# A change to a kernel

A Trainium2 kernel in raw Bass. Each change is traced through the code before it is run; then its result is given, and at the end why.

## The inputs

From the reference program:

~~~python
D_MODEL = 1024
BATCH = 1
SEQ = 256
DEPTH = 1
HEAD_DIM = 64
MOBA_HEADS = 8
MOBA_WIDTH = MOBA_HEADS * HEAD_DIM
MOBA_BLOCK = 256
MOBA_TOPK = 3
MOBA_Q_CHUNK = 16
DIFF_HEADS = 4
DIFF_QK_DIM = HEAD_DIM
DIFF_V_DIM = 2 * HEAD_DIM
DIFF_WIDTH = DIFF_HEADS * DIFF_V_DIM
MIX_WIDTH = MOBA_WIDTH + DIFF_WIDTH
IN_SPLITS = (MOBA_WIDTH, MOBA_WIDTH, MOBA_WIDTH,
             DIFF_HEADS * 2 * DIFF_QK_DIM, DIFF_HEADS * 2 * DIFF_QK_DIM, DIFF_WIDTH)
IN_COLS = sum(IN_SPLITS)
ATTN_Q_BLOCK = 128
ROPE_THETA = 10000.0
EPS = 1e-6
NEG_INF = -1e30
PEER_HEADS = 8
PEER_NKEYS = 128
PEER_EXPERTS = PEER_NKEYS * PEER_NKEYS
PEER_DK = 256
PEER_HALF = PEER_DK // 2
PEER_TOPK = 16
PEER_TOK_CHUNK = 128
MEM_LEN = 256
N_BRANCH = 3
MIX_W = D_MODEL // 2
CONV_K = 3
SB_HEADS = 8
SB_HEAD_DIM = MIX_W // SB_HEADS
SB_BLOCK = 128
RET_HEADS = 4
RET_HEAD_DIM = MIX_W // RET_HEADS
RET_CHUNK = 128
XA_HEADS = 4
XA_HEAD_DIM = D_MODEL // XA_HEADS
D_FF = 4 * D_MODEL
ROPE_BASE = 10000.0
def setup_inputs(seed=0):
    out = dict(first_inputs(seed))
    for name, value in second_inputs(seed + 1).items():
        if name != "x":
            out[name + "_2"] = value
    return out
def setup_inputs(seed=0):
    import zlib
    import numpy as np
    out = dict(_drawn_inputs(seed))
    spreads = {}
    factors = {'attn_norm': 3.49,
     'q_norm_moba': 6.968,
     'k_norm_moba': 8.0,
     'q_norm_diff': 8.0,
     'k_norm_diff': 8.0,
     'lambda_k1': 183.936,
     'lambda_q2': 7.039,
     'lambda_k2': 8.0,
     'moba_out_gain': 7.491,
     'diff_out_gain': 8.0,
     'ffn_norm': 8.0,
     'norm_mix_g_2': 3.257,
     'b_gate_2': 8.0,
     'conv_b_2': 7.764,
     'ret_norm_g_2': 8.0,
     'norm_xa_g_2': 8.0,
     'norm_mem_g_2': 8.0,
     'norm_mlp_g_2': 16.607,
     'final_g_2': 21.632,
     'lambda_q1': 64.0}
    for name, (base, spread) in spreads.items():
        noise = np.random.default_rng([zlib.crc32(name.encode()), seed]).standard_normal(out[name].shape)
        drawn = base * np.exp(spread * noise) if base else spread * noise
        out[name] = __import__('jax').numpy.asarray(drawn.astype(out[name].dtype))
    for name, factor in factors.items():
        out[name] = (out[name] * factor).astype(out[name].dtype)
    return out
~~~

## The kernel

This version passes the check below. Parts that the changes do not touch are left out, as marked.

~~~python
from contextlib import ExitStack
import numpy as np
import concourse.bass as bass
from concourse import mybir
F32 = mybir.dt.float32
F32R = mybir.dt.float32r
U32 = mybir.dt.uint32
ALU = mybir.AluOpType
ACT = mybir.ActivationFunctionType
AX = mybir.AxisListType.X
P = 128
D = 1024
KT = D // P
T = 256
TT = T // P
# ... lines 16 to 18 left out
RING = 4
CHUNK = 1024
SC = 384
# ... lines 22 to 30 stand in the diff
    FIRST[_name] = N_CHUNKS
    N_CHUNKS += _n
# ... lines 33 to 48 left out
for _name, _n in [("cos", 256), ("sin", 256), ("decay", 4 * SC), ("mask", SC), ("tri", 128), ("ones", 128)]:
    C3[_name] = (_c, _n)
# ... lines 51 to 58 stand in the diff
        order.append((key, chunk))
    def norm(name):
        for g in range(4):
            add((name, "hT", g))
    def natural(name, n_cols, kc, first):
        for n in range(n_cols):
            for t in range(TT):
                add((name, n, t), first + (n + 1) * kc - 1)
    def transposed(name, n, first):
        for c in range(n):
# ... lines 69 to 78 stand in the diff
        if 3 <= step < 15:
# ... lines 80 to 85 stand in the diff
    norm("ffn")
    transposed("query", 8, FIRST["query"])
# ... lines 88 to 120 left out
    for g in range(2):
        add(("sbT", g))
    for n in range(3):
        for c in range(2):
# ... lines 125 to 133 stand in the diff
        add(("xs", h))
# ... lines 135 to 142 left out
    for n, (key, chunk) in enumerate(order):
        last = chunk if chunk is not None else passed.get(n, last)
        results += chunk is None
        table[key] = (n, chunk, results, last)
# ... lines 147 to 155 stand in the diff
            keys += [(name, g) for g in range(2 if name in ("reT", "sbT") else 4)]
    return {key: i + 1 for i, key in enumerate(keys)}
def build(nc, x_in, mem_in, stream, sub_keys, c1_in, c2_in, c3_in, fg_in, out):
    at = plan()
    with ExitStack() as ctx:
        sems = {}
        def S(name):
            if name not in sems:
                sems[name] = ctx.enter_context(nc.semaphore(name))
            return sems[name]
        start = -(-nc.sbuf_base // 32) * 32
        place = [0]
        def tensor_at(name, shape, dtype, off):
            return nc.alloc_sbuf_tensor_at(name, [P] + shape, dtype, offset=start + 4 * off)
        def tensor(name, shape, dtype=F32):
            off = place[0]
            place[0] += -(-int(np.prod(shape)) // 8) * 8
            assert start + 4 * place[0] <= nc.sbuf_usable_end
            return tensor_at(name, shape, dtype, off)
# ... lines 175 to 177 left out
        hT_at = place[0]
        hT_hi = tensor("hT_hi", [KT, T], F32R)
        hT_lo = tensor("hT_lo", [KT, T], F32R)
# ... lines 181 to 190 stand in the diff
        hid_hl = tensor_at("hidden_hl", [2, 32, T], F32R, arena_at + 16384)
        banks = [ctx.enter_context(nc.psum_tensor(f"bank{b}", [P, 512], F32)) for b in range(8)]
        slot_loaded = [S(f"slot_loaded{s}") for s in range(RING)]
        bank_evacuated = [S(f"bank_evacuated{b}") for b in range(8)]
        chunk_done, result_done = S("chunk_done"), S("result_done")
        def A(off, n):
            return arena[:, off:off + n]
        def Wk(off, n):
            return A(EARLY_CHUNKS * T + off, n)
        def con(name):
            o, n = C1[name]
            return c1[:, o:o + n]
        used = [0]
        def stats(n):
            used[0] += n
            assert used[0] <= 512
            return stat[:, used[0] - n:used[0]]
        def tiles(ap, t=TT):
            return ap.rearrange("p (t n) -> p t n", t=t)
# ... lines 210 to 214 left out
        xn = tiles(A(0, 2048))
# ... lines 216 to 222 left out
        pT = A(22784, 12 * SC).rearrange("p (m n) -> p m n", m=12)
# ... lines 224 to 229 stand in the diff
        lam = stats(8)
        o_ss, o_rs = stats(24), stats(24)
        ghead = stats(8)
        scores = Wk(0, 4096).rearrange("p (t j n) -> p t j n", t=TT, j=16)
# ... lines 234 to 241 stand in the diff
        half_u = Wk(2560, 512).bitcast(U32).rearrange("p (w t n) -> p w t n", w=2, t=TT)
        half_f = Wk(3072, 512).rearrange("p (w t n) -> p w t n", w=2, t=TT)
        slots = Wk(3584, 512)
# ... lines 245 to 253 stand in the diff
        yT = A(2048, 2048).rearrange("p (k t) -> p k t", k=KT)
# ... lines 255 to 266 left out
        merge = A(0, 2048).rearrange("p (k t) -> p k t", k=KT)
        c3_parts = [(11264, 0, 512), (16896, 512, 1920), (31616, 2432, 256)]
        o_c3 = {k: A(a + o - first, n) for k, (o, n) in C3.items()
# ... lines 270 to 277 stand in the diff
        xp = A(14336, 2048).rearrange("p (h t n) -> p h t n", h=4, t=TT)
        xpT = A(16384, 2048).rearrange("p (h m t) -> p h m t", h=4, m=2)
        xmax, xsum, xrec = stats(8), stats(8), stats(8)
# ... lines 281 to 289 left out
        def take(eng, key):
            n, chunk, results, _ = at[key]
            if chunk is None:
                eng.wait_ge(result_done, results)
            else:
                eng.wait_ge(chunk_done, chunk + 1)
# ... lines 296 to 298 left out
        def wait_evacuated(eng, key):
            n = at[key][0]
            eng.wait_ge(bank_evacuated[n % 8], n // 8 + 1)
        class Own:
            def __init__(self, eng, name):
                self.eng, self.sem, self.n = eng, S(name), 0
            def mark(self, ins):
                ins.then_inc(self.sem, 1)
# ... lines 307 to 314 left out
        def nat_keys(name):
            if name == "y":
                return [(("y", t, half), t, slice(512 * half, 512 * half + 512))
                        for t in range(TT) for half in range(2)]
# ... lines 319 to 324 stand in the diff
            for t in range(TT):
                sp.dma_start(xs[:, t, :], x_in[:, t, :]).then_inc(S(f"x_loaded{t}"), 16)
# ... lines 327 to 332 stand in the diff
                    sp.dma_start(ring[:, s, :], stream[it * RING + s]).then_inc(slot_loaded[s], 16)
            for t in range(TT):
                sp.wait_ge(S("y_ready"), t + 1)
                sp.dma_start(out[t], y_out[:, t, :]).then_inc(S("stored"), 16)
            sp.wait_ge(S("stored"), 16 * TT)
        @block.tensor
        def _(pe):
# ... lines 340 to 347 left out
            def natural(name, kc, n, lhs, first):
                out_t = [open_bank(pe, (name, n, t)) for t in range(TT)]
                for i in range(kc):
                    c = first + n * kc + i
                    wait_weight(c)
                    for t in range(TT):
                        for kk in range(2):
                            k = 2 * i + kk
                            mm = product(out_t[t][:, :], [part[:, t * P:(t + 1) * P] for part in lhs(k)],
                                         weight(c, slice(kk * 512, (kk + 1) * 512)), k == 0, k == 2 * kc - 1)
                    mm.then_inc(chunk_done, 1)
            def transposed_into(out_, c):
                for k in range(KT):
                    mm = product(out_, weight(c, slice(k * P, (k + 1) * P)), h_(k), k == 0, k == KT - 1)
                mm.then_inc(chunk_done, 1)
            def transposed(name, pair):
                bank = open_bank(pe, (name, pair))
                for j in range(2):
                    c = FIRST[name] + 2 * pair + j
                    wait_weight(c)
                    transposed_into(bank[:, j * T:(j + 1) * T], c)
# ... lines 369 to 373 left out
            def norm(name, src):
                pe.wait_ge(S("xn_ready"), 2 * (seq[name] + 1))
                for g in range(4):
                    turn((name, "hT", g), [src[:, t, k * P:(k + 1) * P]
                                           for k in (2 * g, 2 * g + 1) for t in range(TT)])
            def wait_norm(name):
                for g in range(4):
                    wait_evacuated(pe, (name, "hT", g))
            def h_(k):
                return hT[k]
            pe.wait_ge(S("c1_loaded"), 16)
            norm("attn", xn)
# ... lines 386 to 391 stand in the diff
                    turn(("qkT", g, half), [proj1[g][:, t, p * P:(p + 1) * P]
# ... lines 393 to 415 left out
                  .then_inc(result_done, 1)
# ... lines 417 to 423 stand in the diff
                if 3 <= step < 15:
                    turn_probs(step - 3)
                if step >= 4:
                    u = step - 4
# ... lines 428 to 433 stand in the diff
            for g in range(4):
                wait_evacuated(pe, ("mixT", g))
# ... lines 436 to 438 left out
            wait_norm("ffn")
# ... lines 440 to 442 left out
            for c in range(8):
                wait_evacuated(pe, ("query", c))
# ... lines 445 to 454 left out
            def down_four(it):
                for s in range(RING):
                    pe.wait_ge(S("lo_made"), it * RING + (FIRST["down"] + s + 1))
                    if not (isinstance(it, int) and it == 0):
                        pe.wait_ge(S("gelu_done"), it * RING + (s - RING + 1))
                    transposed_into(banks[s][:, 0:T], s)
            down_four(0)
            with pe.Fori(1, EARLY_CHUNKS // RING) as it:
                down_four(it)
            pe.wait_ge(S("slots_ready"), 1)
            turn(("slotT", 0), [slot_i[:, w, t, :] for w in range(2) for t in range(TT)])
            turn(("slotT", 1), [gates[:, t, :] for t in range(TT)])
            with pe.Fori(EARLY_CHUNKS // RING, EXPERT_CHUNKS // RING) as it:
                down_four(it)
            pe.wait_ge(S("gelu_done"), EXPERT_CHUNKS)
# ... lines 470 to 477 stand in the diff
                        mm = pe.matmul(banks[b][:, i * P:(i + 1) * P], onehotA[:, b, i, :], onehotB[:, b, i, :],
                                       start=True, stop=True)
                    mm.then_inc(S("gate_mats"), 1)
# ... lines 481 to 484 left out
            def up_four(it, first=False, last=False):
                for s in range(RING):
                    pe.wait_ge(S("lo_made"), it * RING + (FIRST["up"] + s + 1))
# ... lines 488 to 491 left out
                    mm.then_inc(chunk_done, 1)
# ... lines 493 to 497 left out
            pe.wait_ge(S("yT_ready"), KT)
# ... lines 499 to 559 left out
            pe.wait_ge(S("ret_ready"), 1)
# ... lines 561 to 567 left out
            for n in range(3):
                if n:
                    for g in range(2):
                        wait_evacuated(pe, (("sbT", "reT")[n - 1], g))
                for c in range(2):
                    for half in range(2):
# ... lines 574 to 581 left out
                        mm.then_inc(chunk_done, 1)
# ... lines 583 to 601 stand in the diff
                    for kk in range(2):
# ... lines 603 to 611 stand in the diff
                wait_evacuated(pe, ("xpT", h))
                bank = open_bank(pe, ("xo_h", h))
# ... lines 614 to 619 left out
            for h in range(4):
                wait_evacuated(pe, ("xo_h", h))
# ... lines 622 to 624 left out
            wait_norm("mlp")
# ... lines 626 to 631 left out
        def _(act):
            own = Own(act, "act_own")
            made = [0]
            def hi_parts(last):
                while made[0] <= min(last, N_CHUNKS - 1):
                    c = made[0]
                    act.wait_ge(slot_loaded[c % RING], 16 * (c // RING + 1))
                    if c >= RING:
                        act.wait_ge(chunk_done, c - RING + 1)
                    nc.scalar.activation(w_hi[:, c % RING, :], ring[:, c % RING, :], ACT.Copy)\
                      .then_inc(S("hi_made"), 1)
                    made[0] += 1
            def hi_before(key):
                hi_parts(at[key][3] + RING - 1)
            def copy_out(key, dst, scale=1.0, n=512, last=True, src=None):
                hi_before(key)
                bank = take(act, key)
                ins = nc.scalar.activation(dst, bank[:, 0:n] if src is None else src(bank), ACT.Copy, scale=scale)
                if last:
                    ins.then_inc(evac_sem(key), 1)
            def split_hi(key, dsts, gains=None):
                hi_before(key)
                bank = take(act, key)
                for i, dst in enumerate(dsts):
                    ins = nc.scalar.activation(dst[0], bank[:, i * T:(i + 1) * T], ACT.Copy,
                                               scale=1.0 if gains is None else gains[i])
                ins.then_inc(S("split_hi"), 1)
            def sumsq(name, src, junk):
                if name in BEFORE:
                    hi_parts(LAST[BEFORE[name]] + RING - 1)
                for t in range(TT):
                    if name == "attn":
                        act.wait_ge(S(f"x_loaded{t}"), 16)
                    if name in ADDED:
                        for key, tile, _ in nat_keys(ADDED[name]):
                            if tile == t:
                                wait_evacuated(act, key)
                    nc.scalar.activation(junk[:, t, :], src[:, t, :], ACT.Square,
                                         accum_out=ss[name][:, t:t + 1]).then_inc(S("sumsq"), 1)
            def norm_out(name, gcol):
                for g in range(4):
                    ks = (2 * g, 2 * g + 1)
# ... lines 674 to 683 stand in the diff
                    bank = take(act, ("w_in", n, t))
                    if n < 4:
# ... lines 686 to 691 stand in the diff
            def exps(m):
                act.wait_ge(S("maxes"), m + 1)
                nc.scalar.activation(pm[:, m, 0:P], pm[:, m, 0:P], ACT.Exp, bias=nmax[:, 2 * m:2 * m + 1],
# ... lines 695 to 716 stand in the diff
            for t in range(TT):
# ... lines 718 to 720 left out
            def high_four(it, first, gelu):
                for s in range(RING):
                    act.wait_ge(slot_loaded[s], it * 16 + 16 * (first // RING + 2))
                    act.wait_ge(chunk_done, it * RING + (first + s + 1))
                    nc.scalar.activation(w_hi[:, s, :], ring[:, s, :], ACT.Copy).then_inc(S("hi_made"), 1)
                    if gelu:
                        nc.scalar.activation(arena[:, bass.ds(it * (RING * T) + s * T, T)], banks[s][:, 0:T],
                                             ACT.Gelu).then_inc(S("gelu_done"), 1)
            with act.Fori(0, EARLY_CHUNKS // RING) as it:
                high_four(it, FIRST["down"], True)
# ... lines 731 to 740 stand in the diff
            hi_parts(LAST["up"] + RING - 1)
            act.wait_ge(chunk_done, FIRST["up"] + EXPERT_CHUNKS)
            for k in range(0, KT, 2):
                nc.scalar.activation(yT[:, k, :], banks[k][:, 0:T], ACT.Copy).then_inc(S("yT_ready"), 1)
# ... lines 745 to 756 left out
            for q in range(2):
# ... lines 758 to 760 left out
                nc.scalar.activation(e, e, ACT.Ln, bias=1.0).then_inc(S("log_ready"), 1)
            for c in range(6):
                copy_out(("in_conv", c), cv[:, c // 2, 2 * (c % 2):2 * (c % 2) + 2, :])
            def sigmoid_gate(c):
                hi_before(("in_gate", c))
                bank = take(act, ("in_gate", c))
                for i in range(2):
                    j = 2 * c + i
                    ins = nc.scalar.activation(gate[:, j // KT, j % KT, :], bank[:, i * T:(i + 1) * T], ACT.Sigmoid,
                                               bias=con("b_gate")[:, j:j + 1])
                ins.then_inc(evac_sem(("in_gate", c)), 1)
# ... lines 772 to 775 left out
            for h in range(4):
                copy_out(("ro", h), o_ret[:, :, h * P:(h + 1) * P], n=2 * P,
                         src=lambda bank: tiles(bank[:, 0:2 * P]))
# ... lines 779 to 782 left out
                sigmoid_gate(c)
# ... lines 784 to 791 stand in the diff
                         [con("g_ret")[:, k:k + 1] for k in ks])
# ... lines 793 to 806 stand in the diff
                copy_out(("xq", c), xqT[:, 2 * c:2 * c + 2, :])
            for h in range(4):
# ... lines 809 to 811 left out
                for t in range(TT):
                    i = 2 * h + t
                    ins = nc.scalar.activation(xp[:, h, t, :], bank[:, t * T:(t + 1) * T], ACT.Exp,
                                               bias=xmax[:, i:i + 1], scale=1.0 / 16, accum_out=xsum[:, i:i + 1])
                ins.then_inc(evac_sem(("xs", h)), 1)
# ... lines 817 to 822 left out
            for c in range(16):
# ... lines 824 to 828 left out
                nc.scalar.activation(hid_hl[:, 0, 2 * c:2 * c + 2, :],
                                     relu[c % 4].rearrange("p (j t) -> p j t", j=2), ACT.Square)\
                  .then_inc(evac_sem(("mlp_up", c)), 1)
            sumsq("final", xs, xn2)
        @block.gpsimd
        def _(pool):
# ... lines 835 to 839 left out
            def norm(name):
                pool.wait_ge(S("sumsq"), 2 * (seq[name] + 1))
                rsqrt(rstd[name], ss[name], 1.0 / D, S("rstd"))
# ... lines 843 to 847 left out
            def lo_parts(last):
                last = min(last, N_CHUNKS - 1)
                while made[0] <= last:
                    loops = (last + 1 - made[0]) // RING
                    if made[0] % RING == 0 and loops > 1:
                        with pool.Fori(made[0] // RING, made[0] // RING + loops) as it:
                            for s in range(RING):
                                lo_part(s, it * RING + s)
                        made[0] += RING * loops
                    else:
# ... lines 858 to 903 stand in the diff
        def _(dve):
            own = Own(dve, "dve_own")
            v = nc.vector
            def split_lo(key, dsts, gains=None):
                bank = take(dve, key)
                dve.wait_ge(S("split_hi"), split_at[key])
                for i, dst in enumerate(dsts):
                    b = bank[:, i * T:(i + 1) * T]
                    if gains is None:
                        ins = v.tensor_tensor(dst[1], b, dst[0].bitcast(F32), ALU.subtract)
                    else:
                        ins = v.scalar_tensor_tensor(dst[1], b, gains[i], dst[0].bitcast(F32), ALU.mult, ALU.subtract)
                ins.then_inc(evac_sem(key), 1)
            def norm(name, src, dst, gcol):
                dve.wait_ge(S("rstd"), seq[name] + 1)
                for t in range(TT):
                    v.tensor_scalar(dst[:, t, :], src[:, t, :], rstd[name][:, t:t + 1], None, ALU.mult)\
                     .then_inc(S("xn_ready"), 1)
                for g in range(4):
                    ks = (2 * g, 2 * g + 1)
                    split_lo((name, "hT", g), [hT[k] for k in ks], [gcol[:, k:k + 1] for k in ks])
            def residual(keys):
                for key, t, cols in keys:
                    bank = take(dve, key)
                    v.tensor_tensor(xs[:, t, cols], xs[:, t, cols], bank[:, :], ALU.add)\
# ... lines 929 to 934 stand in the diff
            own.link(v.tensor_tensor(t1[:, 64:128], lams[:, 2, :], lams[:, 3, :], ALU.mult))
# ... lines 936 to 949 left out
            dve.wait_ge(S("c1_loaded"), 16)
            own.mark(v.tensor_copy(ghead[:, 0:4], con("g_heads")[:, 0:4]))
# ... lines 952 to 958 stand in the diff
            for g in range(4):
# ... lines 960 to 963 left out
                for t in range(TT):
                    wait_evacuated(dve, ("w_in", g, t))
# ... lines 966 to 970 left out
                for t in range(TT):
# ... lines 972 to 978 left out
                    for a, b in ((0, 32), (32, 0)):
                        own.mark(v.tensor_tensor(o2[:, :, :, a:a + 32], qt[:, :, :, b:b + 32],
                                                 sg[:, :, a:a + 32].unsqueeze(1).to_broadcast([P, nh, w, 32]),
# ... lines 982 to 987 stand in the diff
                    for m in maps_of(step):
# ... lines 989 to 995 left out
                if 1 <= step < 13:
# ... lines 997 to 1001 left out
                    if u >= 8:
# ... lines 1003 to 1008 left out
                        for t, cols in ((0, slice(0, P)), (1, slice(P, SC))):
                            ins = v.scalar_tensor_tensor(pm[:, a, cols], pm[:, a + 1, cols],
# ... lines 1011 to 1097 left out
            for g in range(2):
                wait_evacuated(dve, ("slotT", g))
# ... lines 1100 to 1110 stand in the diff
                v.tensor_tensor(s4, s4, banks[b][:, :].rearrange("p (t j) -> p j t", t=4), ALU.mult)\
                 .then_inc(S("gated"), 1)
            dve.wait_ge(chunk_done, LAST["down"] + 1)
# ... lines 1114 to 1123 left out
            def split_four(it):
                for s in range(RING):
                    if not (isinstance(it, int) and it == 0):
                        dve.wait_ge(chunk_done, it * RING + (FIRST["up"] + s - RING + 1))
# ... lines 1128 to 1134 left out
            dve.wait_ge(chunk_done, FIRST["up"] + EXPERT_CHUNKS)
# ... lines 1136 to 1212 left out
            v.tensor_tensor(o_ret, o_ret, rg, ALU.mult).then_inc(S("ret_ready"), 1)
# ... lines 1214 to 1223 left out
            for n in range(3):
                for c in range(2):
                    for half in range(2):
# ... lines 1227 to 1231 left out
                        if n == 0:
                            wait_evacuated(dve, ("in_gate", (n * KT + k) // 2))
                            v.tensor_tensor(merge[:, k:k + 2, :], bank[:, :].rearrange("p (k t) -> p k t", k=2), g2,
                                            ALU.mult).then_inc(evac_sem(key), 1)
                        else:
                            wait_evacuated(dve, ("in_gate", (n * KT + k) // 2))
# ... lines 1238 to 1242 left out
                        if n == 2:
                            own.sync()
                            own.link(v.tensor_copy(hT_hi[:, k:k + 2, :], merge[:, k:k + 2, :]))
# ... lines 1246 to 1252 stand in the diff
                own.link(v.tensor_reduce(xmax[:, 2 * h:2 * h + 2], tiles(bank[:, :]), AX, ALU.max, negate=True))
                v.tensor_scalar(xmax[:, 2 * h:2 * h + 2], xmax[:, 2 * h:2 * h + 2], 1.0 / 16, None, ALU.mult)\
                 .then_inc(S("xmaxes"), 1)
            for h in range(4):
                wait_evacuated(dve, ("xs", h))
# ... lines 1258 to 1265 left out
            for c in range(16):
                wait_evacuated(dve, ("mlp_up", c))
# ... lines 1268 to 1272 left out
            dve.wait_ge(S("rstd"), seq["final"] + 1)
            dve.wait_ge(S("fg_loaded"), 16)
            for t in range(TT):
                v.scalar_tensor_tensor(y_out[:, t, :], xs[:, t, :], rstd["final"][:, t:t + 1], fgain,
                                       ALU.mult, ALU.mult).then_inc(S("y_ready"), 1)
# ... lines 1278 to 1318 left out
    w_in, w_in_2 = a["w_in"][0], a["w_in_2"][0]
# ... lines 1320 to 1323 left out
    down = a["peer_down"][0].reshape(NKEY, EXPERT_CHUNKS, KT, P)
    up = a["peer_up"][0].reshape(NKEY, EXPERT_CHUNKS, CHUNK)
# ... lines 1326 to 1348 left out
        np.eye(P, dtype=f), rows(np.arange(P, dtype=f)), columns(a["attn_norm"]), columns(a["ffn_norm"]),
# ... lines 1350 to 1372 left out
~~~

## The check

Each version is built for the chip and then run in the instruction-level simulator with its race detector on. The run must end, and the outputs must be finite and agree with the reference within bounds. A version can fail by a data race, a semaphore race, a deadlock, NaN or inf, wrong values, a read of memory that it has not written, or a refusal by the build. The simulator fills memory that was never written with NaN and refuses most reads of bytes that still belong to an earlier tile.

## Change 1, to the kernel above

~~~diff
--- before.py
+++ after.py
@@ -22,9 +22,9 @@
 PEER_H, PEER_K, NKEY = 8, 16, 128
 EXPERT_CHUNKS = NKEY
 EARLY_CHUNKS = 96
-STREAM = [("w_in", 24), ("w_out", 8), ("query", 16), ("down", EXPERT_CHUNKS), ("up", EXPERT_CHUNKS),
+STREAM = [("w_in", 24), ("xk", 8), ("xv", 8), ("w_out", 8), ("query", 16), ("down", EXPERT_CHUNKS), ("up", EXPERT_CHUNKS),
           ("in_nat", 20), ("in_sqk", 8), ("in_conv", 12), ("in_gate", 24), ("branch", 12), ("w_o", 8),
-          ("xk", 8), ("xv", 8), ("xq", 8), ("xo", 8), ("mlp_up", 32), ("mlp_down", 32)]
+          ("xq", 8), ("xo", 8), ("mlp_up", 32), ("mlp_down", 32)]
 FIRST = {}
 N_CHUNKS = 0
 for _name, _n in STREAM:
@@ -51,8 +51,8 @@
     _c += _n
 N_C3 = _c
 LAST = {_name: FIRST[_name] + _n - 1 for _name, _n in STREAM}
-BEFORE = {"ffn": "w_out", "mix": "up", "mem": "w_o", "xa": "xv", "mlp": "xo", "final": "mlp_down"}
-NORMS = ["attn", "ffn", "mix", "mem", "xa", "mlp", "final"]
+BEFORE = {"ffn": "w_out", "mix": "up", "xa": "w_o", "mlp": "xo", "final": "mlp_down"}
+NORMS = ["attn", "mem", "ffn", "mix", "xa", "mlp", "final"]
 def plan():
     order, passed = [], {}
     def add(key, chunk=None):
@@ -69,10 +69,14 @@
             add((name, c), first + 2 * c + 1)
     norm("attn")
     natural("w_in", 6, 4, FIRST["w_in"])
+    norm("mem")
     for g in range(4):
         for half in range(2):
             add(("qkT", g, half))
     for step in range(12 + 4):
+        for keys, _, _ in memory_work(step):
+            for key, chunk in keys:
+                add(key, chunk)
         if step < 12:
             for m in maps_of(step):
                 add(("score", m))
@@ -80,6 +84,9 @@
             add(("pT", step - 3))
         if step >= 4:
             add(("pv", step - 4))
+    for keys, _, _ in memory_work(16):
+        for key, chunk in keys:
+            add(key, chunk)
     for g in range(4):
         add(("mixT", g))
     natural("w_out", 2, 4, FIRST["w_out"])
@@ -125,9 +132,6 @@
             for half in range(2):
                 add(("branch", n, c, half), FIRST["branch"] + 4 * n + 2 * c + half)
     natural("w_o", 2, 4, FIRST["w_o"])
-    norm("mem")
-    transposed("xk", 4, FIRST["xk"])
-    natural("xv", 2, 4, FIRST["xv"])
     norm("xa")
     transposed("xq", 4, FIRST["xq"])
     for h in range(4):
@@ -147,9 +151,14 @@
     return table
 def maps_of(unit):
     return [unit] if unit < 8 else [8 + 2 * (unit - 8), 9 + 2 * (unit - 8)]
+MEMORY_STEPS = {("xk", 0): 4, ("xk", 1): 6, ("xk", 2): 8, ("xk", 3): 12, ("xv", 0): 13, ("xv", 1): 16}
+def memory_work(step):
+    return [([((name, n), FIRST[name] + 2 * n + 1)] if name == "xk" else
+             [((name, n, t), FIRST[name] + 4 * n + 3) for t in range(TT)], name, n)
+            for (name, n), at_step in MEMORY_STEPS.items() if at_step == step]
 def split_order():
     keys = []
-    for name in ("attn", "mixT", "ffn", "mix", "reT", "sbT", "mem", "xa", "xo_h", "mlp"):
+    for name in ("attn", "mem", "mixT", "ffn", "mix", "reT", "sbT", "xa", "xo_h", "mlp"):
         if name in NORMS:
             keys += [(name, "hT", g) for g in range(4)]
         else:
@@ -181,10 +190,10 @@
         xs = tensor("x_res", [TT, D])
         c1 = tensor("c1", [N_C1])
         stat = tensor("stat", [512])
-        slotT_mem = tensor("slotT", [3 * T])
+        slotT_mem = tensor("slotT", [3 * (T + 8)])
         arena_at = place[0]
         arena = tensor("arena", [32768])
-        onehots_mem = tensor_at("onehot_rows", [2048], F32, hT_at)
+        onehots_mem = tensor_at("onehot_rows", [2 * KT * T], F32, hT_at)
         conv_hl = tensor_at("conv_hl", [2, 4, T], F32R, arena_at + 23424)
         sb_hl = tensor_at("stick_hl", [2, 4, T], F32R, arena_at + 21376)
         re_hl = tensor_at("ret_hl", [2, 4, T], F32R, arena_at + 14848)
@@ -224,6 +233,8 @@
         att = tiles(A(27392, 2048))
         cosg = [A(29440 + 256 * g, 256) for g in range(4)]
         sing = [A(30464 + 256 * g, 256) for g in range(4)]
+        mem, memn = tiles(A(22784, 2048)), tiles(A(24832, 2048))
+        stage = [A(8192 + 512 * i, 512) for i in range(6)] + [A(29440 + 512 * i, 512) for i in range(2)]
         hd_ss = [stats(16) for _ in range(4)]
         hd_rs = [stats(16) for _ in range(4)]
         nmax, psums, prec = stats(32), stats(32), stats(32)
@@ -234,8 +245,7 @@
         top_s = Wk(4096, 512).rearrange("p (t j n) -> p t j n", t=TT, j=16)
         top_u = Wk(4608, 512).bitcast(U32).rearrange("p (t j n) -> p t j n", t=TT, j=16)
         top_f = Wk(5120, 512).rearrange("p (t j n) -> p t j n", t=TT, j=16)
-        slot_flat = slotT_mem[:, :]
-        slotT = slot_flat.rearrange("p (w t) -> p w t", w=3)
+        slotT = slotT_mem[:, :].rearrange("p (w t) -> p w t", w=3)
         cand = Wk(0, 2048).rearrange("p (h n) -> p h n", h=8)
         best_s = Wk(2048, 256).rearrange("p (t h n) -> p t h n", t=TT, h=8)
         pos_u = Wk(2304, 256).bitcast(U32).rearrange("p (t n) -> p t n", t=TT)
@@ -245,9 +255,10 @@
         slot_i = slots.rearrange("p (w t n) -> p w t n", w=2, t=TT)
         gates = Wk(2304, 256).rearrange("p (t n) -> p t n", t=TT)
         gsum = stats(32)
-        tok_i2 = stats(8).rearrange("p (b t) -> p b t", b=2)
+        tok_slots = stats(6).rearrange("p (b w) -> p b w", b=2)
         onehotA = onehots_mem[:, 0:1024].rearrange("p (b t n) -> p b t n", b=2, t=4)
         onehotB = onehots_mem[:, 1024:2048].rearrange("p (b t n) -> p b t n", b=2, t=4)
+        sq_rows = onehots_mem[:, 2048:2816].rearrange("p (b n) -> p b n", b=2)
         queryT = A(4096, 4096).rearrange("p (j t) -> p j t", j=16)
         subk = A(8192, 2048).rearrange("p (j n) -> p j n", j=16)
         S_by_tok = arena[:, :].rearrange("p (j t) -> p j t", t=T)
@@ -270,8 +281,6 @@
                 for a, first, w in c3_parts if first <= o < first + w}
         r_mu, r_ss, r_rs = stats(8), stats(8), stats(8)
         xn2 = tiles(A(0, 2048))
-        mem = tiles(A(6144, 2048))
-        memn = tiles(A(2048, 2048))
         mkT = A(8192, 2048).rearrange("p (j t) -> p j t", j=8)
         mv = tiles(A(10240, 2048))
         xqT = A(12288, 2048).rearrange("p (j t) -> p j t", j=8)
@@ -319,6 +328,7 @@
             return [((name, n, t), t, slice(512 * n, 512 * n + 512)) for n in range(2) for t in range(TT)]
         ADDED = {"ffn": "w_out", "mix": "y", "xa": "w_o", "mlp": "xo", "final": "mlp_down"}
         seq = {m: i for i, m in enumerate(NORMS)}
+        kv_park = nc.dram_tensor("kv_park", (P, 8, 512), F32).ap()
         block = ctx.enter_context(nc.Block())
         @block.sync
         def _(sp):
@@ -327,6 +337,7 @@
             for c in range(RING):
                 sp.dma_start(ring[:, c, :], stream[c]).then_inc(slot_loaded[c], 16)
             sp.dma_start(c2, c2_in).then_inc(S("c2_loaded"), 16)
+            sp.dma_start(mem, mem_in).then_inc(S("mem_loaded"), 16)
             with sp.Fori(1, N_CHUNKS // RING) as it:
                 for s in range(RING):
                     sp.wait_ge(S("lo_made"), it * RING + (s - RING + 1))
@@ -386,6 +397,7 @@
             wait_norm("attn")
             for n in range(6):
                 natural("w_in", 4, n, h_, FIRST["w_in"])
+            norm("mem", memn)
             for g in range(4):
                 pe.wait_ge(S("roped"), g + 1)
                 for half in range(2):
@@ -417,7 +429,15 @@
             for t in range(TT):
                 wait_evacuated(pe, ("w_in", 4, t))
                 wait_evacuated(pe, ("w_in", 5, t))
+            def memory(step):
+                for _, name, n in memory_work(step):
+                    if name == "xk":
+                        transposed(name, n)
+                    else:
+                        natural(name, 4, n, h_, FIRST[name])
+            wait_norm("mem")
             for step in range(16):
+                memory(step)
                 if step < 12:
                     for m in maps_of(step):
                         score(m)
@@ -428,6 +448,7 @@
                     g, w, h = (4, 64, u) if u < 8 else (5, 128, u - 8)
                     wait_evacuated(pe, ("pT", u))
                     attend(("pv", u), pT[:, u, :], [proj1[g][:, t, h * w:(h + 1) * w] for t in range(TT)], w)
+            memory(16)
             pe.wait_ge(S("att_normed"), 1)
             for g in range(4):
                 turn(("mixT", g), [att[:, t, k * P:(k + 1) * P] for k in (2 * g, 2 * g + 1) for t in range(TT)])
@@ -470,8 +491,8 @@
             def gate_pair(it):
                 for b in range(2):
                     later = not (isinstance(it, int) and it == 0)
-                    pe.wait_ge(S("onehotA_ready"), it * 2 + (b + 1))
-                    pe.wait_ge(S("onehotB_ready"), it * 2 + (b + 1))
+                    for who in ("dve_rows", "act_rows", "pool_rows"):
+                        pe.wait_ge(S(who), it * 2 + (b + 1))
                     if later:
                         pe.wait_ge(S("gated"), it * 2 + (b - 1))
                     for i in range(4):
@@ -583,19 +604,13 @@
             pe.wait_ge(S("merged"), 4)
             for n in range(2):
                 natural("w_o", 4, n, h_, FIRST["w_o"])
-            norm("mem", memn)
-            wait_norm("mem")
-            for c in range(4):
-                transposed("xk", c)
-            for n in range(2):
-                natural("xv", 4, n, h_, FIRST["xv"])
             norm("xa", xn2)
             wait_norm("xa")
             for c in range(4):
                 transposed("xq", c)
             for c in range(4):
-                wait_evacuated(pe, ("xk", c))
                 wait_evacuated(pe, ("xq", c))
+            pe.wait_ge(S("kv_loaded"), 16)
             for h in range(4):
                 bank = open_bank(pe, ("xs", h))
                 for t in range(TT):
@@ -603,9 +618,6 @@
                         mm = pe.matmul(bank[:, t * T:(t + 1) * T], xqT[:, 2 * h + kk, t * P:(t + 1) * P],
                                        mkT[:, 2 * h + kk, :], start=(kk == 0), stop=(kk == 1))
                 mm.then_inc(result_done, 1)
-            for n in range(2):
-                for t in range(TT):
-                    wait_evacuated(pe, ("xv", n, t))
             for h in range(4):
                 pe.wait_ge(S("xprobs"), h + 1)
                 turn(("xpT", h), [xp[:, h, t, m * P:(m + 1) * P] for m in range(2) for t in range(TT)])
@@ -674,10 +686,10 @@
                     split_hi((name, "hT", g), [hT[k] for k in ks], [gcol[:, k:k + 1] for k in ks])
             act.dma_start(c1[:, :], c1_in).then_inc(S("c1_loaded"), 16)
             sumsq("attn", xs, xn)
+            act.wait_ge(S("c1_loaded"), 16)
+            norm_out("attn", con("g_attn"))
             act.wait_ge(S("lam_sums"), 1)
             nc.scalar.activation(lam[:, 2:4], lam[:, 0:2], ACT.Exp).then_inc(S("lam_exp"), 1)
-            act.wait_ge(S("c1_loaded"), 16)
-            norm_out("attn", con("g_attn"))
             for n in range(6):
                 for t in range(TT):
                     hi_before(("w_in", n, t))
@@ -686,6 +698,10 @@
                         nc.scalar.activation(sq1[n][:, t * 512:(t + 1) * 512], bank[:, :], ACT.Square)\
                           .then_inc(S("squares"), 1)
                     copy_out(("w_in", n, t), proj1[n][:, t, :])
+                if n == 3:
+                    act.wait_ge(S("mem_loaded"), 16)
+                    sumsq("mem", mem, memn)
+            norm_out("mem", con("g_mem"))
             for g in range(4):
                 for half in range(2):
                     copy_out(("qkT", g, half), qkT[g][:, 2 * half:2 * half + 2, :])
@@ -695,22 +711,35 @@
                                      accum_out=psums[:, 2 * m:2 * m + 1])
                 nc.scalar.activation(pm[:, m, P:SC], pm[:, m, P:SC], ACT.Exp, bias=nmax[:, 2 * m + 1:2 * m + 2],
                                      accum_out=psums[:, 2 * m + 1:2 * m + 2]).then_inc(S("exps"), 1)
+            def memory_out(step):
+                for keys, name, n in memory_work(step):
+                    for i, (key, _) in enumerate(keys):
+                        piece = n if name == "xk" else 4 + 2 * i + n
+                        copy_out(key, stage[piece])
+                        wait_evacuated(act, key)
+                        act.dma_start(kv_park[:, piece, :], stage[piece]).then_inc(S("kv_parked"), 16)
+            act.wait_ge(S("roped"), 4)
             for step in range(13):
                 if step < 12:
                     for m in maps_of(step):
                         exps(m)
+                memory_out(step + 2)
                 if step >= 1:
                     u = step - 1
                     copy_out(("pT", u), pT[:, u, :], n=SC)
+            memory_out(15)
+            hi_parts(LAST["xv"])
             for u in range(4, 12):
                 wait_evacuated(act, ("pv", u))
             nc.scalar.activation(xn, att, ACT.Square).then_inc(S("att_squares"), 1)
+            memory_out(16)
             act.wait_ge(S("head_gain"), 1)
             for g in range(4):
                 ks = (2 * g, 2 * g + 1)
                 split_hi(("mixT", g), [hT[k] for k in ks], [ghead[:, k:k + 1] for k in ks])
             sumsq("ffn", xs, xn)
             norm_out("ffn", con("g_ffn"))
+            act.wait_ge(S("kv_parked"), 16 * 8)
             act.dma_start(subk, sub_keys).then_inc(S("subk_loaded"), 16)
             for c in range(8):
                 copy_out(("query", c), queryT[:, 2 * c:2 * c + 2, :])
@@ -731,10 +760,25 @@
             made[0] = FIRST["down"] + EARLY_CHUNKS + RING
             act.wait_ge(S("gate_args"), 1)
             nc.scalar.activation(gates, best_s.rearrange("p t h n -> p t (h n)"), ACT.Exp).then_inc(S("gate_exps"), 1)
-            copy_out(("slotT", 0), slotT[:, 0:2, :])
-            copy_out(("slotT", 1), slotT[:, 2, :], n=T)
+            copy_out(("slotT", 0), slotT[:, 0:2, 0:T], src=lambda bank: tiles(bank[:, :]))
+            copy_out(("slotT", 1), slotT[:, 2, 0:T], n=T)
             with act.Fori(EARLY_CHUNKS // RING, EXPERT_CHUNKS // RING) as it:
                 high_four(it, FIRST["down"], True)
+            def rows_i2(it):
+                for b in range(2):
+                    if not (isinstance(it, int) and it == 0):
+                        act.wait_ge(S("gate_mats"), it * 2 + (b - 1))
+                    for i in range(3):
+                        ins = nc.scalar.activation(sq_rows[:, b, i * P:(i + 1) * P], con("iota"), ACT.Square,
+                                                   scale=-1.0, bias=slotT[:, 1, bass.ds(it * 8 + (4 * b + i), 1)])
+                    ins.then_inc(S("act_squares"), 1)
+                    act.wait_ge(S("act_squares"), it * 2 + (b + 1))
+                    nc.scalar.activation(onehotB[:, b, 0:3, :].rearrange("p t n -> p (t n)"), sq_rows[:, b, :],
+                                         ACT.Relu, scale=-1.0, bias=1.0).then_inc(S("act_rows"), 1)
+            act.wait_ge(chunk_done, LAST["down"] + 1)
+            rows_i2(0)
+            with act.Fori(1, T // 8) as it:
+                rows_i2(it)
             with act.Fori(0, EXPERT_CHUNKS // RING - 1) as it:
                 high_four(it, FIRST["up"], False)
             made[0] = FIRST["up"] + EXPERT_CHUNKS
@@ -784,8 +828,6 @@
             for q in range(2):
                 copy_out(("so", q), o_stick[:, :, 256 * q:256 * q + 256].rearrange("p t (h d) -> p t h d", h=4),
                          src=lambda bank: bank[:, :].rearrange("p (h t d) -> p t h d", h=4, t=TT))
-            act.wait_ge(S("ret_ready"), 1)
-            act.dma_start(mem, mem_in).then_inc(S("mem_loaded"), 16)
             for g in range(2):
                 ks = (2 * g, 2 * g + 1)
                 split_hi(("reT", g), [(re_hl[:, 0, k, :], re_hl[:, 1, k, :]) for k in ks],
@@ -793,14 +835,7 @@
             act.wait_ge(S("conv_ready"), 1)
             for g in range(2):
                 split_hi(("sbT", g), [(sb_hl[:, 0, k, :], sb_hl[:, 1, k, :]) for k in (2 * g, 2 * g + 1)])
-            act.wait_ge(S("mem_loaded"), 16)
-            sumsq("mem", mem, memn)
-            norm_out("mem", con("g_mem"))
-            for c in range(4):
-                copy_out(("xk", c), mkT[:, 2 * c:2 * c + 2, :])
-            for n in range(2):
-                for t in range(TT):
-                    copy_out(("xv", n, t), mv[:, t, 512 * n:512 * n + 512])
+            act.dma_start(A(8192, 4096), kv_park.rearrange("p i n -> p (i n)")).then_inc(S("kv_loaded"), 16)
             sumsq("xa", xs, xn2)
             norm_out("xa", con("g_xa"))
             for c in range(4):
@@ -858,46 +893,49 @@
                         lo_part(made[0] % RING, made[0])
                         made[0] += 1
             own.link(nc.gpsimd.memset(minus_half, -0.5))
+            nc.gpsimd.memset(slotT[:, :, T:T + 8], 0.0)
             norm("attn")
             for g in range(4):
-                lo_parts(FIRST["w_in"] + 4 * (g + 1) - 1 + RING - 1)
+                lo_parts(FIRST["w_in"] + 4 * (g + 1) - 1 + RING + 1)
                 pool.wait_ge(S("head_sums"), g + 1)
                 rsqrt(hd_rs[g], hd_ss[g], 1.0 / 64, S("head_rstd"))
-            lo_parts(LAST["w_in"] + RING - 1)
+            norm("mem")
+            lo_parts(LAST["xv"])
             pool.wait_ge(S("att_sums"), 2)
             rsqrt(o_rs[:, 0:16], o_ss[:, 0:16], 1.0 / 64, S("att_rstd"))
             rsqrt(o_rs[:, 16:24], o_ss[:, 16:24], 1.0 / 128, S("att_rstd"))
             lo_parts(LAST["w_out"] + RING - 1)
             norm("ffn")
             lo_parts(LAST["down"] + RING)
-            def copy_tokens(it, step):
-                nc.gpsimd.tensor_copy(tok_i2[:, step % 2, :], slot_flat[:, bass.ds(it * 8 + (4 * step + T), 4)])\
-                  .then_inc(S("tok_copied"), 1)
-            def onehots(it):
+            def copy_token(it, step):
+                nc.gpsimd.tensor_copy(tok_slots[:, step % 2, :], slotT[:, :, bass.ds(it * 8 + (4 * step + 3), 1)]
+                                      .rearrange("p w o -> p (w o)")).then_inc(S("token_copied"), 1)
+            def token_rows(it):
                 for b in range(2):
                     if not (isinstance(it, int) and it == 0):
                         pool.wait_ge(S("gate_mats"), it * 2 + (b - 1))
-                    pool.wait_ge(S("tok_copied"), it * 2 + (b + 1))
+                    pool.wait_ge(S("token_copied"), it * 2 + (b + 1))
                     if not (isinstance(it, int) and it == 0 and b == 0):
-                        pool.wait_ge(S("onehotB_ready"), it * 2 + b)
-                    copy_tokens(it, b + 1)
-                    for i in range(4):
-                        ins = nc.gpsimd.tensor_scalar(onehotB[:, b, i, :], con("iota"), tok_i2[:, b, i:i + 1], None,
-                                                      ALU.is_equal)
-                    ins.then_inc(S("onehotB_ready"), 1)
+                        pool.wait_ge(S("pool_rows"), it * 2 + b)
+                    copy_token(it, b + 1)
+                    tok = tok_slots[:, b, :]
+                    nc.gpsimd.tensor_scalar(onehotA[:, b, 3, :], con("iota"), tok[:, 0:1], tok[:, 2:3],
+                                            ALU.is_equal, ALU.mult)
+                    nc.gpsimd.tensor_scalar(onehotB[:, b, 3, :], con("iota"), tok[:, 1:2], None, ALU.is_equal)\
+                      .then_inc(S("pool_rows"), 1)
             for g in range(2):
                 wait_evacuated(pool, ("slotT", g))
-            copy_tokens(0, 0)
+            copy_token(0, 0)
             pool.wait_ge(chunk_done, LAST["down"] + 1)
-            onehots(0)
+            token_rows(0)
             with pool.Fori(1, T // 8) as it:
-                onehots(it)
+                token_rows(it)
             lo_parts(LAST["up"] + RING - 1)
             norm("mix")
-            lo_parts(FIRST["in_gate"] + 11 + RING - 1)
+            lo_parts(FIRST["in_gate"] + 11 + RING + 1)
             pool.wait_ge(S("ret_sums"), 1)
             rsqrt(r_rs, r_ss, 1.0 / 128, S("ret_rstd"))
-            for name in ("mem", "xa", "mlp", "final"):
+            for name in ("xa", "mlp", "final"):
                 lo_parts(LAST[BEFORE[name]] + RING - 1)
                 norm(name)
         @block.vector
@@ -929,6 +967,8 @@
                      .then_inc(evac_sem(key), 1)
                 for key, _, _ in keys:
                     wait_evacuated(dve, key)
+            dve.wait_ge(S("c1_loaded"), 16)
+            norm("attn", xs, xn, con("g_attn"))
             dve.wait_ge(S("c2_loaded"), 16)
             lams = o_c2["lams"].rearrange("p (w n) -> p w n", w=4)
             own.link(v.tensor_tensor(t1[:, 0:64], lams[:, 0, :], lams[:, 1, :], ALU.mult))
@@ -952,7 +992,6 @@
             own.sync()
             v.tensor_scalar(ghead[:, 4:8], con("g_heads")[:, 4:8], 1.0 - LAMBDA_INIT, None, ALU.mult)\
              .then_inc(S("head_gain"), 1)
-            norm("attn", xs, xn, con("g_attn"))
             dve.wait_ge(S("lam_exp"), 1)
             own.link(v.tensor_tensor(lam[:, 4:5], lam[:, 3:4], lam[:, 2:3], ALU.subtract))
             own.link(v.tensor_scalar(lam[:, 5:6], lam[:, 4:5], -LAMBDA_INIT, None, ALU.add))
@@ -982,6 +1021,8 @@
                                                  ALU.mult))
                 own.sync()
                 v.tensor_tensor(proj1[g].rearrange("p t n -> p (t n)"), t1, t2, ALU.add).then_inc(S("roped"), 1)
+            dve.wait_ge(S("mem_loaded"), 16)
+            norm("mem", mem, memn, con("g_mem"))
             mask = o_c2["mask"]
             for step in range(12 + 2):
                 if step < 12:
@@ -1100,11 +1141,11 @@
             def onehot_rows(it, b):
                 if not (isinstance(it, int) and it == 0):
                     dve.wait_ge(S("gate_mats"), it * 2 + (b - 1))
-                for i in range(4):
+                for i in range(3):
                     tok = bass.ds(it * 8 + (4 * b + i), 1)
                     ins = v.tensor_scalar(onehotA[:, b, i, :], con("iota"), slotT[:, 0, tok], slotT[:, 2, tok],
                                           ALU.is_equal, ALU.mult)
-                ins.then_inc(S("onehotA_ready"), 1)
+                ins.then_inc(S("dve_rows"), 1)
             def apply_gates(it, step, b):
                 dve.wait_ge(S("gate_mats"), it * 2 + (step + 1))
                 s4 = S_by_tok[:, :, bass.ds(it * 8 + 4 * step, 4)]
@@ -1246,7 +1287,6 @@
                             v.tensor_tensor(hT_lo[:, k:k + 2, :], merge[:, k:k + 2, :],
                                             hT_hi[:, k:k + 2, :].bitcast(F32), ALU.subtract).then_inc(S("merged"), 1)
             residual(nat_keys("w_o"))
-            norm("mem", mem, memn, con("g_mem"))
             norm("xa", xs, xn2, con("g_xa"))
             for h in range(4):
                 bank = take(dve, ("xs", h))
~~~

### Trace

1. Hunks in order.
   - STREAM moves xk and xv behind w_in.
   - NORMS moves the mem norm to second place; BEFORE drops its mem entry and gives xa `w_o`.
   - plan() moves 12 keys (4 mem, 4 xk, 4 xv) ahead of the slotT keys. split_order follows.
   - slotT rows grow to T+8, and onehots_mem grows to 4096 words.
   - mem, memn and stage get new arena places. tok_slots and sq_rows are new.
   - kv_park is a new DRAM tensor. SP loads mem early.
   - PE gets memory(step), three row semaphores and a kv_loaded wait.
   - ACT gets memory_out, rows_i2 and the kv_park store and reload.
   - Pool gets a pad memset and token_rows. DVE moves norm attn and norm mem, and makes three rows per group.

2. Stream counts. FIRST is w_in 0, xk 24, xv 32, w_out 40, query 48, down 64, up 192, and the total stays 484. All loop bases are multiples of RING = 4, so the ring loops keep their slots.

3. Norm counts. ACT's sumsq and Pool's rstd run attn, mem, ffn, mix, xa, mlp, final, and DVE's xn_ready runs the same order up to mlp. For mem, Pool waits sumsq 4 and PE waits xn_ready 4. Pool's first lookahead reaches chunk 8. hi 8 needs chunk_done 5, and PE gets there without head_sums. For g=3 it reaches chunk 20, whose hi needs chunk_done 17, also free of head_sums 4. No cycle there.

4. Key numbers after the change: attn 0-3, w_in 4-15, mem 16-19, qkT 20-27, scores 28-31 with pT0 at 32, xk0 33, xk1 40, xk2 47, xk3 64, xv0 67-68, pv11 73, xv1 74-75. Could a memory key close a slot cycle? pv5 (55) reuses xk2's bank (47), which ACT copies in its step 6. pv10 (72) reuses xk3's (64), copied in ACT step 10. Key 75 reuses xv0's (67), copied in ACT step 11. ACT reaches each of these before the reuse is needed.

5. Weights for the last xv group: `hi_parts(LAST["xv"])` reaches chunk 39 and needs chunk_done 36, which is xv0 finished. It stands before ACT's wait on pv 4..11. Pool's lo_parts(39) stands before att_sums. Both close.

6. hT contents. ACT overwrites hT for mem only after taking PE's transposes, which follow the w_in matmuls on PE. The Trainium skill says PE matmuls complete in program order. mixT turns follow memory(16) on PE, so that overwrite is ordered too.

7. Staging. xk n goes to piece n, xv (n,t) to piece 4+2t+n. The reload to A(8192,4096) gives mkT at 8192+512n and mv at 10240+1024t+512n, which matches. Each store waits for its copy's evacuation increment, and `kv_parked` 128 precedes the subk load into 8192. Pieces 6 and 7 sit on cosg[0..3], whose last reads precede `roped` 4, awaited by ACT. top_u also overlaps that range, but comes after subk through the scores. Other tenants of 8192-11264 and 22784-26880 are in lines left out.

8. Gate rows. ACT computes relu(1-(i2-iota)^2), which is exact for integer indices. sq_rows ends at word 2816 of 4096. Its reuse waits gate_mats for the same b, and the relu waits act_squares. The slotT bias read follows chunk_done for the last down chunk, which depends on gelus issued after ACT's slotT copies. Pool's last copy reads column 8*31+8+3 = 259, inside 264, and the pad was memset. token_copied starts at 1 and is awaited at 2it+b+1, consistent. The three row semaphores each reach 2it+b+1 per group.

9. Fixed banks. The down stage does not take banks from the plan: `transposed_into(banks[s][:, 0:T], s)` uses banks 0-3, and ACT reads `banks[s]` for Gelu. In its middle stand `pe.wait_ge(S("slots_ready"), 1)` and `turn(("slotT", 0), ...)`, whose bank follows the plan number: `bank_evacuated[n % 8]`. Where do these keys land?

10. Before the change, 84 keys end with query: 24 through qkT, 40 in the steps, 4 mixT, 4 w_out, 4 ffn, 8 query. The product scores are 2·16·128 = 4096 columns, eight banks, so slotT gets 92 and 93, banks 4 and 5, clear of down. The key lines themselves are left out, but the old placement had to be outside 0-3 for the same reason. The change adds 12 earlier keys: 104 and 105, banks 0 and 1. The shift is 12 mod 8 = 4 whatever the hidden count is, unless an unseen line realigns the plan.

11. Is bank 0 guarded? After chunk 92 in bank 0, ACT's Gelu reads it. PE's slotT turn waits slots_ready and its own plan slot (key 96), neither of which counts gelu_done. Next, down chunk 96 into bank 0 waits `gelu_done` ≥ 93, while ACT copies slotT out only after gelu 96. So PE may write bank 0 while ACT still has slotT to read there. No printed wait orders the pair. The Trainium skill states that a TensorE write against a ScalarE read in one bank and quadrant is a collision.

12. Later consumers add nothing worse: gate matmuls on banks 0 and 1 follow gelu_done 128, after the slotT copies. The other risks are unseen arena tenants and the size-1 merge in copy_token. Ranked, the slotT bank overlap comes first and holds on any schedule if no hidden line realigns the keys. The forecast is a data race in PSUM, with doubt from the omitted plan lines.

Verdict before the run: it fails with a data race (chance of passing: 38 in 100).

### Result

The version failed with a data race.

~~~text
PsumBankConflict: PSUM bank conflict (core 0): Activation READ(bank0) and the earlier PE WRITE(bank0) both use PSUM bank 0, partitions 0-31, and nothing orders them: the earlier instruction is PE instruction #3615 and engine Activation is only synchronized with PE instructions through #3596.
Prior Instruction I-1942 :  PE Matmult out=[dt.float32@bank0_set:[[512, 128], [1, 256]]] in=[dt.float32r@hT_lo_53_set+1280:[[2048, 128], [1, 256]], dt.float32r@w_hi_50_set+640:[[4096, 128], [1, 128]]] start_tensor_calc=False stop_tensor_calc=False tile_size=(128, 128) tile_position=(0, 0) 
Current Instruction I-6699 : ACT Activation wait:S[result_done]>=73 out=[dt.float32@slotT_57_set:[[792, 128], [264, 2], [1, 256]]] in=[dt.float32@bank0_set:[[512, 128], [1, 512]], 0, 1, 0] func=ActivationFunctionType.Copy  update:S[bank_evacuated0]++1
~~~

## Trying a fix

Step 11 found this: PE #3615 is a down matmul into bank0 columns 0-255, and Activation's slotT copy, at `result_done` 73, knows PE only through #3596. Both directions need ordering: Gelu reads before the turns, slotT copies before later down writes. Waits on PE supply both.

~~~diff
--- before.py
+++ after.py
@@ -484,6 +484,9 @@
                 down_four(it)
             pe.wait_ge(S("slots_ready"), 1)
+            pe.wait_ge(S("gelu_done"), EARLY_CHUNKS)
             turn(("slotT", 0), [slot_i[:, w, t, :] for w in range(2) for t in range(TT)])
             turn(("slotT", 1), [gates[:, t, :] for t in range(TT)])
+            for g in range(2):
+                wait_evacuated(pe, ("slotT", g))
             with pe.Fori(EARLY_CHUNKS // RING, EXPERT_CHUNKS // RING) as it:
                 down_four(it)
~~~

The turns now follow all 96 early Gelus, and the second down loop follows both slotT copies. ACT needs no later down chunk for either: it already holds high parts through down chunk 99 and waits for DVE's gate work and PE's turns. So no cycle appears. The added waits bring no new count. The risk is a second fault further on, in unseen arena tenants, the token rows or the reload of `kv_park`. Chance of passing: 66 in 100.

The patched version deadlocked.

~~~text
DeadlockException: Deadlock detected!
simulate(): machine quiescent with 24 timeline(s) still parked — deadlock:
  core 0 I-3698: parked on SemWait { wait: SyncWait { sync_type: semaphore, id: 104, ant_name: Some("bank_evacuated0"), wait_mode: sem_ge_imm, wait_value: Some(21), wait_reg: None }, receive_overhead_ns: 12 }
  core 0 I-7151: parked on SemWait { wait: SyncWait { sync_type: semaphore, id: 104, ant_name: Some("bank_evacuated0"), wait_mode: sem_ge_imm, wait_value: Some(21), wait_reg: None }, receive_overhead_ns: 8 }
  core 0 I-7153: parked on DeviceAcquire { device: Engine { engine: Activation, component: WAIT_STAGE }, role: OTHER, parts: DeviceParts { mask: 65535, mode: 0 } }
  core 0 I-7155: parked on DeviceAcquire { device: Engine { engine: Activation, component: WAIT_STAGE }, role: OTHER, parts: DeviceParts { mask: 65535, mode: 0 } }
[cut]
~~~

### A second try, on top of the first

The PSUM conflict is gone, and the run now shows a deadlock that it hid. The message, which is cut, has two waits for `bank_evacuated0` at 21, the evacuation of key 160; one likely is PE's, one ACT's. By count that key likely lies beside retention, after gate key 5. The change raised Pool's lookahead there from `RING - 1` to `RING + 1`, chunk `FIRST["in_gate"]` + 16. ACT's `hi_before(("in_gate", 5))` reaches only + 14; high part + 16 needs `chunk_done` of chunk + 12, gate key 6. Pool stands there before `ret_rstd`, so DVE likely cannot evacuate key 160, and PE and ACT cannot go on to gate key 6. The repair must keep Pool within + 14. The same raise for w_in closes, as the attention gates nothing there.

~~~diff
--- before.py
+++ after.py
@@ -936,5 +936,5 @@
             lo_parts(LAST["up"] + RING - 1)
             norm("mix")
-            lo_parts(FIRST["in_gate"] + 11 + RING + 1)
+            lo_parts(FIRST["in_gate"] + 11 + RING - 1)
             pool.wait_ge(S("ret_sums"), 1)
             rsqrt(r_rs, r_ss, 1.0 / 128, S("ret_rstd"))
~~~

Pool now stops at chunk 14 of in_gate, whose high part ACT makes for gate key 5, so `ret_rstd` no longer depends on gate key 6. The next `lo_parts` call makes the remaining parts. No count changes. The remaining risk is later: the `kv_park` reload into 8192 to 12288 follows ACT's sbT split and not the merges, and unseen tenants may still be read there. Chance of passing: 72 in 100.

The patched version passed the check.

The run confirms that Pool's shorter lookahead ends the deadlock; that DVE held key 160 was a guess at left-out lines. The PE waits cure the bank fault with little more order than needed: chunk 96, on bank 0, waits for the copy out of bank 1 too. Chunks 98 and 99 stand behind chunk 97 in PE's program order, and chunk 97 has to wait for that copy in any case. The `gelu_done` wait, untested alone, likely repeats order that `gate_exps` gives. Banks 4-7 for down and Gelu would be another place, but how they are freed from the product scores is in left-out lines. Not run on a chip.

## Why change 1 failed

The rule is in the Trainium skill's PSUM page: a TensorE write and a ScalarE read in one bank and quadrant need ordering. Before the change slotT lay in banks 4 and 5, clear of the down stage's fixed banks 0-3, so no wait was needed. A chip could raise a collision, and by the code the matmuls of down chunk 96 could also overwrite slot indices before they are copied (not run).

The second fault is a cycle of waits. An engine may look ahead only as far as parts that its producer makes without the looking engine's own later result. `hi_before` adds `RING - 1`, and the old Pool line added the same. With `RING + 1` Pool needs two high parts beyond those, before `rsqrt(r_rs, ...)` gives `ret_rstd`. The run that passed with only this line changed bears that out; the path from `ret_rstd` back to PE and ACT lies in left-out lines.

The trace in hindsight. The forecast was right for the first fault. Steps 9 to 11 decided it: fixed banks, the shift of 12 keys, and the missing wait; they hold. Step 10 inferred eight score keys from left-out lines, and the message confirms them: 4+4+8+40+4+4 = 64 result keys, plus 8, plus slotT itself, is 73. That also settles the doubt about a hidden realignment. Step 7 places the other tenants of 22784-26880 in left-out lines, but `pT = A(22784, 12 * SC)` is printed and covers `mem` and `memn`. It does no harm: ACT writes `pT` after `norm_out("mem", ...)`, which takes PE's turns of `memn`. The race detector found no race in the arena places of step 7 in the passing run. The trace checked Pool's raised lookahead for w_in in step 3 but skipped the same raise for in_gate, and the first patched run deadlocked until that line went back.

To carry over. When a change adds entries to a rotating PSUM bank plan, recompute modulo 8 the bank of each planned key that is live beside a stage with hard-coded banks, and check which wait orders the two. When it lengthens a lookahead, check at every place it stands that the producer gets that far without the waiting engine.
